# A change to a kernel

A Trainium2 kernel in raw Bass. Each change is traced through the code before it is run; then its result is given, and at the end why.

## The inputs

From the reference program:

~~~python
D_MODEL = 1024
BATCH = 1
SEQ = 1024
DEPTH = 1
DEC_BATCH = 8
DEC_SEQ = 4
PAST_LEN = 2048
PAGE_SIZE = 128
D_MIX = D_MODEL
D_SSM = D_MIX // 2
D_DIFF = D_MIX - D_SSM
P_SSM = 64
H_SSM = D_SSM // P_SSM
N_STATE = 128
SSM_GROUPS = 2
HEADS_PER_GROUP = H_SSM // SSM_GROUPS
CONV_W = 4
CONV_DIM = D_SSM + 2 * SSM_GROUPS * N_STATE
SSD_CHUNK = 128
DH_DIFF = 64
H_DIFF = D_DIFF // (2 * DH_DIFF)
Q_BLOCK = 128
N_BUCKETS = 32
REL_MAX_DIST = 128
N_KEYS = 128
N_EXPERTS = N_KEYS * N_KEYS
PEER_HEADS = 8
PEER_TOPK = 16
D_KEY = 256
PEER_BLOCK = 128
PLE_DIM = 256
IN_COLS = D_SSM + CONV_DIM + H_SSM + 3 * D_DIFF
SPLIT_AT = (D_SSM, D_SSM + CONV_DIM, D_SSM + CONV_DIM + H_SSM,
            D_SSM + CONV_DIM + H_SSM + D_DIFF, D_SSM + CONV_DIM + H_SSM + 2 * D_DIFF)
NEG_INF = -1e30
RMS_EPS = 1e-6
kernel_name = 'hybrid_ssd_diffattn_peer_step'
~~~

The reference program's inputs, by name, type and shape:

~~~text
x_prompt: float32 [1, 1024, 1024]
x_sample: float32 [8, 4, 1024]
cache_k: float32 [1, 160, 128, 4, 2, 64]
cache_v: float32 [1, 160, 128, 4, 128]
state_ssm: float32 [1, 8, 8, 64, 128]
state_conv: float32 [1, 8, 3, 1024]
page_table: int32 [8, 16]
p_prompt: float32 [1, 1, 1024, 256]
p_sample: float32 [1, 8, 4, 256]
g_mix: float32 [1, 1024]
w_in: float32 [1, 1024, 3080]
conv_w: float32 [1, 4, 1024]
conv_b: float32 [1, 1024]
dt_bias: float32 [1, 8]
a_log: float32 [1, 8]
d_skip: float32 [1, 8]
g_ssm_norm: float32 [1, 512]
lam_q1: float32 [1, 64]
lam_k1: float32 [1, 64]
lam_q2: float32 [1, 64]
lam_k2: float32 [1, 64]
g_diff_norm: float32 [1, 128]
rel_bias: float32 [32, 4]
w_out: float32 [1, 1024, 1024]
g_ffn: float32 [1, 1024]
w_query: float32 [1, 1024, 2048]
sub_keys: float32 [1, 2, 128, 128]
expert_u: float32 [1, 16384, 1024]
expert_v: float32 [1, 16384, 1024]
w_ple: float32 [1, 256, 1024]
w_ple_gate: float32 [1, 1024, 1024]
g_ple: float32 [1, 1024]
g_final: float32 [1024]
~~~

## The kernel

This version passes the check below. Parts that the changes do not touch are left out, as marked.

~~~python
import math
from contextlib import ExitStack
import concourse.bass as bass
from concourse import mybir
F32 = mybir.dt.float32
I32 = mybir.dt.int32
U32 = mybir.dt.uint32
ALU = mybir.AluOpType
ACT = mybir.ActivationFunctionType
AX_X = mybir.AxisListType.X
ds = bass.ds
P = 128
# ... lines 13 to 39 left out
PH, TOPK = 8, 16
# ... lines 41 to 89 left out
def project(nc, t, mid):
# ... lines 91 to 96 left out
    for c, (name, _) in enumerate(CHUNKS):
# ... lines 98 to 106 left out
        UNITS.append((c, name, "few", 0, 0))
# ... lines 108 to 129 left out
    with ExitStack() as ctx:
# ... lines 131 to 150 left out
        few = st.sb("few", [P, 2, P])
# ... lines 152 to 272 left out
        def unit(pe, n):
# ... lines 274 to 288 left out
            elif kind == "few":
# ... lines 290 to 314 left out
            else:
                taken(pe, unit_of("q", "few", 0))
# ... lines 317 to 463 left out
        def take_vector(dve, v, n):
# ... lines 465 to 468 left out
            if kind == "few":
# ... lines 470 to 474 left out
                elif name == "k":
                    v.did(dve.tensor_copy(few_qk[:, 1, :], bank[n % 2][:, 0:P]))
                    ins = dve.tensor_copy(few[:, slot, :], bank[n % 2][:, 0:P])
                else:
                    ins = dve.tensor_copy(few[:, slot, :], bank[n % 2][:, 0:P])
# ... lines 480 to 638 left out
        def few_tensor(pe, at):
# ... lines 640 to 683 left out
        def few_scalar(act, at):
            if at == 2:
                act.wait_ge(f_abs, 1)
                act.activation(f_ea[:], f_ea[:], ACT.Exp).then_inc(f_log, 1)
                act.wait_ge(f_log, 1)
                act.activation(f_ln[:], f_ea[:], ACT.Ln, bias=one[0:DEC]).then_inc(f_log, 1)
            elif at == 4:
                act.wait_ge(f_conv, 1)
                act.activation(f_xc, f_xw[:, 0, :], ACT.Silu).then_inc(f_act, 1)
                act.wait_ge(f_z_in, 32)
                act.activation(f_z, f_z, ACT.Silu).then_inc(f_gated, 1)
            elif at == 6:
                act.wait_ge(f_acs_up, 1)
                act.activation(f_dec[:], f_dec[:], ACT.Exp).then_inc(f_decays, 1)
                act.activation(f_eac[:], f_acs[:], ACT.Exp).then_inc(f_decays, 1)
                act.activation(f_et.rearrange("p b h -> p (b h)"), q_sm[:, 2 * HS:2 * HS + DEC_B * HS],
                               ACT.Exp).then_inc(f_decays, 1)
                act.wait_ge(f_less, 1)
                act.activation(f_el, f_el, ACT.Exp).then_inc(f_grown, 1)
            elif at == 7:
                act.wait_ge(f_turned, 1)
                act.activation(f_bcT, q_bc, ACT.Copy).then_inc(f_bc, 1)
            elif at == 10:
                act.wait_ge(f_y_up, 1)
                for i in range(G):
                    part = slice(i * HALF, (i + 1) * HALF)
                    act.activation(f_sq[:, part], f_y[:, part], ACT.Square, accum_out=f_ss[:, i:i + 1]).then_inc(f_squared, 1)
                act.wait_ge(f_squared, G)
                root(act, f_rs[:], f_ss[:], HALF, eps[0:DEC]).then_inc(f_rooted, 1)
# ... lines 713 to 716 left out
        def few_vector(dve, v, at):
# ... lines 718 to 796 left out
        with nc.Block() as block:
# ... lines 798 to 835 left out
            def _(pool):
                def rows_out(n):
# ... lines 838 to 842 left out
                    for q in range(4):
                        pool.dma_start(dst[at:at + DEC, c0 + q * P:c0 + (q + 1) * P],
                                       few[q * DEC:(q + 1) * DEC, slot, :]).then_inc(few_out[slot], 16)
# ... lines 846 to 853 left out
                for n in range(N):
# ... lines 855 to 857 left out
                    if kind == "few" and name != "q":
# ... lines 859 to 871 left out
                    if at is not None and at[1] == 3 and at[0]:
# ... lines 873 to 888 left out
            def _(act):
# ... lines 890 to 902 left out
                for n in range(N):
# ... lines 904 to 913 left out
                    if r is not None:
# ... lines 915 to 917 left out
                    elif UNITS[n][1:3] in (("x1", "few"), ("x0", "few")):
# ... lines 919 to 923 left out
                    if ssd_phase(n) is not None:
                        ssd_scalar(act, *ssd_phase(n))
                    if n >= FEW:
                        few_scalar(act, n - FEW)
                    if n == unit_of("k", "few", 0):
# ... lines 929 to 934 left out
            def _(dve):
# ... lines 936 to 949 left out
                for n in range(N):
# ... lines 951 to 955 left out
                    if n >= FEW + 8:
                        few_vector(dve, v, n - FEW)
                    take_vector(dve, v, n)
                    r = block_row(n)
                    if r is not None:
# ... lines 961 to 967 left out
                    if ssd_phase(n) is not None:
# ... lines 969 to 971 left out
                    if FEW <= n < FEW + 8:
                        few_vector(dve, v, n - FEW)
                few_vector(dve, v, N - FEW)
            @block.tensor
            def _(pe):
                pe.wait_ge(zeroed, 6)
                sum_tensor(pe, 0)
                for n in range(N):
# ... lines 980 to 990 left out
                    if ssd_phase(n) is not None:
# ... lines 992 to 996 left out
def lambdas(act, dve, v, lq, prod, sums, lam, ready, back):
    if dve is not None:
# ... lines 999 to 1447 left out
def experts(nc, t):
# ... lines 1449 to 1455 left out
    PAIRS = PH // 2
    TILES = NT
    LAST = NT - 1
    FULL = 4
# ... lines 1460 to 1462 left out
    FIRST_ROW = [GRP * min(k, FULL) for k in range(TILES)] + [GRP * FULL + 1]
    FIRST_U = [SLOTS * min(k, FULL) for k in range(TILES)] + [SLOTS * FULL + QUADS]
    BLOCKS = N_EXP // P
    BURST = 3
    ORDER = [2, 3, 1] + list(range(FULL, LAST))
    SMALL = VH - P * 2
    SMALL_RING = RING * 2 * D // SMALL
    def is_full(k):
        return k < FULL or k == LAST
    def tile_of(c):
        return next(k for k in range(TILES) if c < FIRST_CALL[k + 1])
    def place_of(c):
# ... lines 1475 to 1478 left out
        elif k < FULL or k == LAST:
            slot, size = (c - FIRST_CALL[1 if k < FULL else LAST]) % RING, 2 * D
        else:
            slot, size = (c - FIRST_CALL[FULL]) % SMALL_RING, SMALL
        return slot + (0 if is_full(k) else RING), slot * size, size
    def row_of(k, j):
        at = k - FULL
# ... lines 1486 to 1494 left out
    with ExitStack() as ctx:
# ... lines 1496 to 1548 left out
        (h_in, xT_a, xT_v, mT_a, mT_v, m_turned, h_parked, m_parked, mT_parked, m_in, aT_in, mT_in, h_dots, h_taken) = (
            st.sem(n) for n in ("h_in", "xT_a", "xT_v", "mT_a", "mT_v", "m_turned", "h_parked", "m_parked", "mT_parked",
                                "m_in", "aT_in", "mT_in", "h_dots", "h_taken"))
# ... lines 1552 to 1561 left out
        (turned, projected, h1_ready, squared, rooted, inverted, m_ready, scored, ranked,
         negated, grown, v_done, divided) = (
            st.sem(n) for n in (
                "turned", "projected", "h1_ready", "squared", "rooted", "inverted",
                "m_ready", "scored", "ranked", "negated", "grown", "v_done", "divided"))
        (few_in, few_turned, few_taken, few_projected, few_h1, few_squared, few_rooted, few_inverted, few_m, parked, few_scored,
         few_ranked, few_negated, few_grown, few_gates, few_idx, back_in) = (
            st.sem(n) for n in (
                "few_in", "few_turned", "few_taken", "few_projected", "few_h1", "few_squared", "few_rooted", "few_inverted",
                "few_m", "parked", "few_scored", "few_ranked", "few_negated", "few_grown", "few_gates",
# ... lines 1572 to 1605 left out
        def pause(steps):
            return (None for _ in range(steps))
        def quarter(j):
            return slice(j * SUB, (j + 1) * SUB)
        def groups_of(k):
            return GRP if k < FULL else 1 if k == LAST else 0
        def full_pair(q):
            return q if q < FIRST_PAIR[FULL] else q - FIRST_PAIR[LAST] + FIRST_PAIR[FULL]
        def after(*parts):
            for part in parts:
                yield from part
# ... lines 1617 to 1628 left out
        def h_row(c):
# ... lines 1630 to 1632 left out
            at = PLACES[c][1] + (0 if k - FULL < 2 else end - first - SUB)
# ... lines 1634 to 1649 left out
        def first_tensor(pe):
# ... lines 1651 to 1661 left out
            turn(pe, m).then_inc(m_turned, 1)
# ... lines 1663 to 1677 left out
        def first_scalar(act):
# ... lines 1679 to 1684 left out
            act.wait_ge(m_turned, 1)
            act.activation(aT[:, 0:4, :].rearrange("p k q -> p (k q)"), pt[0][:], ACT.Copy).then_inc(mT_a, 1)
            few_take(act, 1)
        def first_vector(dve):
# ... lines 1689 to 1696 left out
            dve.wait_ge(m_turned, 1)
# ... lines 1698 to 1712 left out
            dve.wait_ge(rooted, a + 1)
            dve.reciprocal(rs[:], rs[:]).then_inc(inverted, 1)
            dve.wait_ge(inverted, a + 1)
            dve.scalar_tensor_tensor(out=mix_of(a), in0=h1[:], scalar=rs[:], in1=g[:], op0=ALU.mult,
                                     op1=ALU.mult).then_inc(m_ready, 1)
        def ahead_sync(sp):
            def mix_load(a):
                k = ORDER[a - 1]
                if a == 1:
                    sp.wait_ge(copied, GRP)
                elif a > 2:
                    sp.wait_ge(m_turned, a - 1)
                    sp.wait_ge(m_parked, 16 * parked_m(a - 2))
                sp.dma_start(mix_of(a), t["mix"][k * P:(k + 1) * P, :]).then_inc(mix_in[(a + 1) % 2], 16)
            def h_load(a):
                k = ORDER[a - 1]
                if a == 1:
                    sp.wait_ge(seeded, 1)
                else:
                    sp.wait_ge(h_parked, 16 * (a - 1))
                    sp.wait_ge(m_ready, a)
                sp.dma_start(h1[:], t["x_all"][k * P:(k + 1) * P, :]).then_inc(h_in, 16)
            mix_load(1)
            mix_load(2)
            h_load(1)
# ... lines 1738 to 1743 stand in the diff
                if k < FULL:
                    sp.dma_start(t["park_m"][rows_k, :], mix_of(a)).then_inc(m_parked, 16)
                if a + 1 < LAST:
                    h_load(a + 1)
                sp.wait_ge(mT_a, a + 1)
                sp.wait_ge(mT_v, a + 1)
                if k >= FULL:
                    dst = t["park_mT"].rearrange("p (c q) -> p c q", q=4 * P)[:, :, (k - FULL) * P:(k - FULL + 1) * P]
                    sp.dma_start(dst, mT).then_inc(mT_parked, 16)
                elif k > 1:
                    sp.dma_start(t["park_aT"][(k - 2) * P:(k - 1) * P, :], mT.rearrange("p c q -> p (c q)")).then_inc(
                        mT_parked, 16)
                if a + 2 < LAST:
                    mix_load(a + 2)
        def parked_m(a):
            return sum(1 for k in ORDER[:a] if k < FULL)
        def parked_mT(a):
            return sum(1 for k in ORDER[:a] if k > 1)
        def ahead_tensor(pe):
            yield from pause(2)
            for a in range(1, LAST + 1):
                if a < LAST:
# ... lines 1766 to 1772 stand in the diff
                        pe.wait_ge(xT_v, a + 1)
                    else:
                        pe.wait_ge(h1_ready, 2 * a)
                    pe.wait_ge(m_ready, a)
                    turn(pe, mix_of(a - 1)).then_inc(m_turned, 1)
# ... lines 1778 to 1784 stand in the diff
                    pe.wait_ge(mT_a, a)
                    pe.wait_ge(mT_v, a)
                else:
                    pe.wait_ge(xT_a, a + 1)
                    pe.wait_ge(xT_v, a + 1)
                yield from out_project(pe, a, BURST)
                yield from pause(2)
# ... lines 1792 to 1802 stand in the diff
                    if ORDER[a - 2] == 1:
                        yield from pause(13)
                if a == LAST:
                    return
                yield from pause(8)
                square_scalar(act, a)
# ... lines 1809 to 1822 stand in the diff
                    if ORDER[a - 2] == 1:
                        yield from pause(13)
                if a == LAST:
                    return
                yield from pause(4)
                add_vector(dve, a, 0)
                yield from pause(3)
                add_vector(dve, a, 1)
                yield
        def take_turned(eng, a):
            eng.wait_ge(m_turned, a)
            if a > 2:
# ... lines 1835 to 1842 stand in the diff
                pe.wait_ge(aT_in, 16 * (k - 1))
            else:
                pe.wait_ge(mT_in, 16)
            pe.wait_ge(rows_a, FIRST_ROW[k])
            pe.wait_ge(rows_v, FIRST_ROW[k])
            done = 0
            for n in range(4):
                for c in range(KT):
                    if k == 1:
                        tokens_T = mT[:, c, :]
                    elif k < FULL:
                        tokens_T = aT[:, c, :]
                    else:
                        tokens_T = mT4[:, c, (k - FULL) * P:(k - FULL + 1) * P]
                    mm = pe.matmul(pk[n][:].rearrange("p j n -> p (j n)"), tokens_T, w2[:, c, n * 512:(n + 1) * 512],
                                   start=(c == 0), stop=(c == KT - 1))
                    if c == KT - 1:
                        mm.then_inc(scored, 1)
                    done += 1
                    if done % burst == 0:
                        yield from pause(every)
        def look_tensor(pe, k):
            if k == 1:
                yield from ahead_tensor(pe)
# ... lines 1867 to 1880 stand in the diff
                act.activation(gate_f[:, h, :], best[:, h, :], ACT.Exp, bias=neg[:, h:h + 1],
                               accum_out=total[:, h:h + 1]).then_inc(grown, 1)
                if h % 2:
                    yield
            yield from pause(4)
            act.wait_ge(divided, k)
            flat = gate_f[:].rearrange("p h k -> p (h k)")
            for j in range(GRP):
                for q in range(GRP):
                    act.activation(gate_cur[k % 2][quarter(q), j:SLOTS:GRP], flat[quarter(j), q:SLOTS:GRP], ACT.Copy).then_inc(gates_out, 1)
                    if q % 2:
                        yield
        def look_vector(dve, k, v):
            if k > 1:
                yield from pause(20)
            for n in range(PAIRS):
                dve.wait_ge(scored, 4 * k + n + 1)
                yield from search(dve, n, v, pk[n], ranked, PAIRS * k + n + 1, k - 1 if n == 0 else 0)
                if k > 1:
                    yield from pause(3)
            dve.tensor_scalar(neg[:], best[:, :, 0], -1.0, None, ALU.mult).then_inc(negated, 1)
            for j in range(GRP):
                for q in range(GRP):
                    dve.tensor_copy(idx_cur[k % 2][quarter(q), j:SLOTS:GRP],
                                    idx_f[quarter(j), q:SLOTS:GRP]).then_inc(idx_ready, 1)
                    if q % 2:
                        yield
            dve.wait_ge(grown, PH * k)
            v.step(dve.reciprocal(total[:], total[:]))
            dve.tensor_tensor(gate_f[:], gate_f[:], wide(total[:], [P, PH, TOPK]), ALU.mult).then_inc(divided, 1)
        def dense_tensor(pe):
# ... lines 1912 to 1928 left out
        def dense_scalar(act):
            step, lag = 0, 2
            for b in range(BLOCKS):
                at = (KT * (b + 1) - 1) // BURST + lag
                yield from pause(at - step)
                step = at
                act.wait_ge(h_dots, b + 1)
                if b >= 2:
                    act.wait_ge(h_out[b % 2], 16 * (b // 2))
                act.activation(h_buf[b % 2], pt[b % 2][:], ACT.Gelu).then_inc(h_taken, 1)
        def block_load(sp, b):
            if b >= 3:
                sp.wait_ge(h_dots, b - 2)
            sp.dma_start(block_buf[b % 3], t["uT"][b * P:(b + 1) * P, :].rearrange("p (c e) -> p c e", e=P)).then_inc(
                block_in[b % 3], 16)
        def block_store(sp, b):
            sp.wait_ge(h_taken, b + 1)
            dst = bass.AP(t["expert_vh"].tensor, b * P * VH, [[VH, P], [V_AT + D, 2], [1, V_AT]])
            sp.dma_start(dst, h_buf[b % 2].rearrange("p (a q) -> p a q", q=V_AT)).then_inc(h_out[b % 2], 16)
        def stored_out(sp, k):
            sp.wait_ge(out_v, k)
            sp.wait_ge(out_a, k)
            sp.dma_start(t["h2"][(k - 1) * P:k * P, :], work[:]).then_inc(stored, 16)
        def tokens_load(sp, k):
            sp.wait_ge(mT_parked, 16 * (LAST - 2))
            sp.wait_ge(projected, 2 * LAST)
            if k > 2:
# ... lines 1956 to 1966 stand in the diff
            sp.wait_ge(m_ready, LAST)
            if k > 1:
                sp.wait_ge(seeded, k)
            sp.dma_start(h1[:], t["park_h"][(k - 1) * P:k * P, :]).then_inc(h_in, 16)
        def search(dve, n, v, s, ranked, rank, freed):
            for j in range(4):
                v.did(dve.max(top[:, j, 0:8], s[:, j, :]))
            yield
            v.settle()
            for j in range(4):
                v.did(dve.match_replace(s_less[:, j, :], top[:, j, 0:8], s[:, j, :], NEG))
            yield
            v.settle()
            for j in range(4):
                v.did(dve.max(top[:, j, 8:16], s_less[:, j, :]))
            yield
            for j in range(4):
                v.did(dve.max_index(top_i[:, j, 0:8], top[:, j, 0:8], s[:, j, :]))
            yield
            v.settle()
            for j in range(4):
                v.did(dve.max_index(top_i[:, j, 8:16], top[:, j, 8:16], s_less[:, j, :]))
            yield
            for h in range(2):
                v.did(dve.tensor_tensor(cand[:, h], wide(top[:, 2 * h, :], [P, TOPK, TOPK]),
# ... lines 1992 to 2005 left out
            dve.max(best[:, 2 * n + 1, 8:16], cand_less[:, 1, :]).then_inc(ranked, 1)
            yield
            v.settle()
            dve.wait_ge(ranked, rank)
# ... lines 2010 to 2043 left out
                mm = pe.transpose(few_bank[:, c, :], m_few[:, c * P:(c + 1) * P], ident[0:DEC, 0:DEC])
            mm.then_inc(few_turned, 1)
        def few_take(act, k):
            act.wait_ge(few_turned, k + 1)
            act.activation(few_T[:], few_bank, ACT.Copy).then_inc(few_taken, 1)
        def few_project(pe):
            pe.wait_ge(few_taken, 1)
            for c in range(KT):
                for q in range(GRP):
                    mm = pe.matmul(acc[0][quarter(q), 0:D // GRP], few_T[:, c, :], wo[:, c, q * (D // GRP):(q + 1) * (D // GRP)],
                                   start=(c == 0), stop=(c == KT - 1), tile_position=(0, q * SUB))
            mm.then_inc(few_projected, 1)
        def few_add(dve):
            dve.wait_ge(few_projected, 1)
            for q in range(GRP):
                part = h1_few[:, q * (D // GRP):(q + 1) * (D // GRP)]
                dve.tensor_tensor(part, part, acc[0][quarter(q), 0:D // GRP], ALU.add).then_inc(few_h1, 1)
        def few_square(act):
            act.wait_ge(few_h1, GRP)
            act.activation(sq_few, h1_few, ACT.Square, accum_out=few_ssq).then_inc(few_squared, 1)
            act.wait_ge(few_squared, 1)
            root(act, few_rs, few_ssq, D, eps[0:DEC]).then_inc(few_rooted, 1)
        def few_norm(dve):
            dve.wait_ge(few_rooted, 1)
            dve.reciprocal(few_rs, few_rs).then_inc(few_inverted, 1)
            dve.wait_ge(few_inverted, 1)
# ... lines 2070 to 2076 stand in the diff
                                   w2[:, c, q * 512:(q + 1) * 512], start=(c == 0), stop=(c == KT - 1),
                                   tile_position=(0, q * SUB))
                if c == KT - 1:
# ... lines 2080 to 2100 stand in the diff
            for h in range(2):
                act.activation(flat[:, h, :], best[:, h, :], ACT.Exp, bias=neg[:, h:h + 1],
                               accum_out=total[:, h:h + 1]).then_inc(few_grown, 1)
        def first_found(dve, v, n):
            v.settle()
            dve.tensor_scalar(neg[:, 2 * n:2 * n + 2], best[:, 2 * n:2 * n + 2, 0], -1.0, None, ALU.mult).then_inc(negated0, 1)
            at, end = n * QUADS, (n + 1) * QUADS
            for j in range(GRP):
                for q in range(GRP):
                    dve.tensor_copy(idx_cur[0][quarter(q), at + j:end:GRP], idx_f[quarter(j), at + q:end:GRP]).then_inc(
                        idx0, 1)
                if j % 2:
                    yield
        def first_divide(dve, v, n):
            two = slice(2 * n, 2 * n + 2)
            dve.wait_ge(grown0, 2 * (n + 1))
            v.step(dve.reciprocal(total[:, two], total[:, two]))
            dve.tensor_tensor(gate_f[:, two], gate_f[:, two], wide(total[:, two], [P, 2, TOPK]), ALU.mult).then_inc(
                divided0, 1)
        def first_grow(act, n):
            act.wait_ge(ranked, n + 1)
            act.wait_ge(negated0, n + 1)
            for h in range(2 * n, 2 * n + 2):
                act.activation(gate_f[:, h, :], best[:, h, :], ACT.Exp, bias=neg[:, h:h + 1],
                               accum_out=total[:, h:h + 1]).then_inc(grown0, 1)
        def first_gates(act, n):
            act.wait_ge(divided0, n + 1)
            flat = gate_f[:].rearrange("p h k -> p (h k)")
            at, end = n * QUADS, (n + 1) * QUADS
            for j in range(GRP):
                for q in range(GRP):
                    act.activation(gate_cur[0][quarter(q), at + j:end:GRP], flat[quarter(j), at + q:end:GRP],
                                   ACT.Copy).then_inc(gates0, 1)
                yield
        def rest_vector(dve, v):
            for n in range(1, PAIRS):
                dve.wait_ge(scored, n + 1)
                for step, _ in enumerate(search(dve, n, v, pk[n], ranked, n + 1, 0)):
                    if n >= 2 and step == 6:
                        first_divide(dve, v, n - 1)
# ... lines 2141 to 2147 stand in the diff
                first_grow(act, n)
# ... lines 2149 to 2155 stand in the diff
        def fold_out(eng, c):
            if c in (1, 3):
                eng.wait_ge(fold_taken[1], c // 2 + 1)
            else:
                eng.wait_ge(fold_taken[0], c // 2 + 1 if c < 4 else c - 1)
        def fold_queries(pe, first, last):
            for c in range(first, last):
                if c % 4 == 0:
                    pe.wait_ge(wq_in[c // 4], 16)
                if c == 0:
                    pe.wait_ge(keys_in, 32)
                elif c == 1:
                    pe.wait_ge(few_h1, GRP)
                else:
                    fold_out(pe, c - 2)
                if c == 5:
                    pe.wait_ge(few_taken, 2)
                for j in range(KT):
                    mm = pe.matmul(fold_bank(c)[j // 4][:, j % 4 * P:(j % 4 + 1) * P] if c % 2 else fold_bank(c)[j // 4][:, j % 4, :],
                                   wqT[:, c, j * P:(j + 1) * P], keysT[:, c % 2, :], start=True, stop=True)
                mm.then_inc(folded, 1)
        def fold_take(eng, copy, half, cs):
            for c in cs:
                eng.wait_ge(folded, c + 1)
                cols = slice(c * KEYS, (c + 1) * KEYS)
# ... lines 2181 to 2292 left out
        def end_tensor(pe, j):
# ... lines 2294 to 2307 left out
            yield from pause(5)
# ... lines 2309 to 2334 left out
            yield from pause(SLOT - 16)
        def end_scalar(act, begun, closed):
            if begun is not None:
# ... lines 2338 to 2345 left out
            if closed is not None:
# ... lines 2347 to 2355 left out
            yield from pause(4)
            if begun is not None:
# ... lines 2358 to 2362 left out
            yield from pause(4)
            if closed is not None:
# ... lines 2365 to 2367 left out
                act.wait_ge(e_squared, j + 2 if begun is not None else j + 1)
# ... lines 2369 to 2373 left out
            yield from pause(SLOT - 8)
        def end_vector(dve, begun, closed):
            yield from pause(6)
            if closed is not None:
# ... lines 2378 to 2388 left out
            yield from pause(1 if closed is not None else 3)
            if begun is not None:
# ... lines 2391 to 2396 left out
            yield from pause(5)
            if closed is not None:
# ... lines 2399 to 2409 left out
            yield from pause(SLOT - 14)
# ... lines 2411 to 2472 left out
            dve.wait_ge(e_rooted2, LAST + 1)
            dve.reciprocal(rs2[j], rs2[j]).then_inc(e_inverted2, 1)
            dve.wait_ge(e_inverted2, LAST + 1)
            dve.wait_ge(few_g2_in, 16 * GRP)
            dve.scalar_tensor_tensor(out=few_y, in0=h3_few, scalar=rs2[j], in1=few_g2, op0=ALU.mult, op1=ALU.mult).then_inc(
                y_up, 1)
        def ends(part, eng, k):
            yield from pause(4)
            if k == LAST - 1:
                for j in range(LAST - 1):
                    yield from part(eng, j, j - 1 if j else None)
            else:
                yield from part(eng, LAST - 1, LAST - 2)
                yield from part(eng, None, LAST - 1)
        def ends_tensor(pe, k):
            yield from pause(4)
            for j in range(LAST - 1) if k == LAST - 1 else (LAST - 1,):
                yield from end_tensor(pe, j)
        def scale_gate(act):
            act.wait_ge(gate_in, 32)
            act.wait_ge(g1_in, 16)
            act.activation(same_token.rearrange("p (q t) -> p q t", q=GRP), pick_row[:].unsqueeze(1).to_broadcast([P, GRP, SUB]),
                           ACT.Copy).then_inc(same_up, 1)
            for c in range(KT):
                act.activation(wg[:, c, :], wg[:, c, :], ACT.Copy, scale=g1[:, c:c + 1]).then_inc(scaled_in, 1)
# ... lines 2498 to 2504 stand in the diff
            def _(sp):
                sp.dma_start(m[:], t["mix"][0:P, :]).then_inc(mix_in[1], 16)
                sp.dma_start(h1[:], t["x_all"][0:P, :]).then_inc(h_in, 16)
                sp.dma_start(m_few, t["mix"][SEQ:SEQ + DEC, :]).then_inc(few_in, 16)
                sp.dma_start(h1_few, t["x_all"][SEQ:SEQ + DEC, :]).then_inc(few_in, 16)
                sp.dma_start(g[:], spread(t["g_ffn"])).then_inc(g_in, 16)
                for c in range(2):
                    sp.dma_start(keysT[:, c, :], t["keysT"][:, c, :]).then_inc(keys_in, 16)
                sp.wait_ge(wo_in, 16 * KT)
                for n in range(4):
                    src = t["w_queryT"][4 * n * P:4 * (n + 1) * P, :].rearrange("(c p) d -> p c d", p=P)
                    sp.dma_start(wqT[:, 4 * n:4 * n + 4, :], src).then_inc(wq_in[n], 16)
                sp.dma_start(pick_row[:], t["pick_row"]).then_inc(consts, 16)
                sp.wait_ge(few_h1, GRP)
                sp.dma_start(t["park"][0:DEC, :], h1_few).then_inc(parked, 16)
                sp.wait_ge(few_m, 1)
                sp.dma_start(t["park"][DEC:2 * DEC, :], m_few).then_inc(parked, 16)
                ahead_sync(sp)
                rows_load(sp, 1)
                tokens_load(sp, 2)
                sp.wait_ge(mT_parked, 16 * (LAST - 2))
                sp.wait_ge(projected, 2 * LAST)
                sp.dma_start(mT4.rearrange("p c q -> p (c q)"), t["park_mT"]).then_inc(mT_in, 16)
                for b in range(3):
                    block_load(sp, b)
                starts = {(k - 1) * SLOTS * BURST // KT: k for k in range(1, FULL)}
# ... lines 2531 to 2539 left out
                for k in range(FULL, LAST):
# ... lines 2541 to 2561 left out
            def _(pool):
                pool.iota(iota_i, pattern=[[1, TOPK]], base=0, channel_multiplier=0).then_inc(iota_up, 1)
                fold_out(pool, 2 * PH - 1)
                for k in range(TILES):
# ... lines 2566 to 2569 left out
                    for i in range(TILE_CALLS[k]):
# ... lines 2571 to 2573 left out
                        if c == FIRST_CALL[1] + RING - 1:
                            pool.wait_ge(m_parked, 16 * (FULL - 1))
                            pool.wait_ge(mT_parked, 16 * (LAST - 2))
                            pool.wait_ge(m_turned, LAST)
                        if c == FIRST_CALL[FULL]:
                            for n in range(2):
                                pool.wait_ge(h_out[n], 16 * BLOCKS // 2)
                        if freed_by(c) is not None:
                            pool.wait_ge(v_used, freed_by(c) // PAIR + 1)
                        slot, at, _ = PLACES[c]
                        index = bass.IndirectOffsetOnAxis((idx_cur[k % 2] if k < LAST else idx_few)[:, i:i + 1], 0)
                        if is_full(k):
                            pool.indirect_dma_start(ring_flat[:, at:at + 2 * D], None, t["expert_uv"], index).then_inc(
                                came[slot], 16)
                        else:
                            first, end = row_of(k, i % GRP)
                            pool.indirect_dma_start(ring_flat[:, at:at + end - first], None, t["expert_vh"], index,
                                                    element_offset=first).then_inc(came[slot], 16)
            @block.scalar
            def _(act):
                act.dma_start(ident[:], t["ident"]).then_inc(ident_in, 16)
                for k in range(KT):
                    act.dma_start(wo[:, k, :], t["w_out"][k * P:(k + 1) * P, :]).then_inc(wo_in, 16)
                act.wait_ge(set_up, 2)
                first_scalar(act)
                fold_take(act, lambda out, src: act.activation(out, src, ACT.Copy), 0, range(4, 2 * PH))
                first_grow(act, 0)
                for j in range(GRP):
                    rows_scalar(act, 0, j)
                for _ in first_gates(act, 0):
                    pass
                act.wait_ge(consts, 16)
                dense = dense_scalar(act)
                for k in range(TILES):
                    if k == 0:
                        sides = [ahead_scalar(act), after(rest_scalar(act), look_scalar(act, 1))]
# ... lines 2610 to 2616 stand in the diff
                    else:
                        act.wait_ge(few_gates, 1)
                    for q in range(FIRST_PAIR[k], end):
                        i = (q - FIRST_PAIR[k]) * PAIR
                        if is_full(k):
                            f = full_pair(q)
                            half = f % HALVES
                            if k == 0 and i % QUADS == 0:
                                act.wait_ge(gates0, GRP * GRP * (i // QUADS + 1))
                            act.wait_ge(u_used, PAIR * (f + 1))
                            act.activation(act_out[:, half, :], dots[:, half, :], ACT.Gelu).then_inc(gelu_done, 1)
                            act.wait_ge(gelu_done, f + 1)
                            for p in range(PAIR):
                                act.activation(coef[:, half, p:p + 1], act_out[:, half, p:p + 1], ACT.Copy,
                                               scale=(gate_cur[k % 2] if k < LAST else gate_few)[:, i + p:i + p + 1]).then_inc(coef_ready, 1)
                            if q >= HALVES:
                                act.wait_ge(v_used, q + 1 - HALVES)
                            act.wait_ge(coef_ready, PAIR * (f + 1))
                            for p in range(PAIR):
                                ins = act.activation(diag[:, q % HALVES, p, :], pick_row[:], ACT.Copy, scale=coef[:, half, p:p + 1])
                            ins.then_inc(diag_ready, 1)
                        for _ in range(PAIR):
                            for side in sides:
                                next(side, None)
                        if k and q == FIRST_PAIR[k]:
                            out_scalar(act, k - 1)
                        if k + 1 < TILES and q + 2 >= end:
                            if k + 1 < LAST:
                                for side in sides:
                                    if side is not dense or k == FULL - 1:
# ... lines 2647 to 2651 left out
                    for side in sides:
                        if side is not dense:
                            for _ in side:
                                pass
                out_scalar(act, LAST)
                last_scalar(act)
            @block.vector
            def _(dve):
                v = Tally(dve, v_done)
                dve.memset(eps[:], EPS).then_inc(set_up, 1)
                dve.wait_ge(iota_up, 1)
                dve.tensor_copy(iota[:], iota_i).then_inc(set_up, 1)
                dve.wait_ge(g_in, 16)
                dve.wait_ge(set_up, 2)
                first_vector(dve)
                dve.wait_ge(scored, 1)
                for _ in search(dve, 0, v, pk[0], ranked, 1, 0):
                    pass
                for _ in first_found(dve, v, 0):
                    pass
                rest = rest_vector(dve, v)
                first_divide(dve, v, 0)
                for j in range(GRP):
                    rows_vector(dve, 0, j)
                for k in range(TILES):
# ... lines 2677 to 2683 stand in the diff
                    if FULL <= k < LAST:
                        dve.wait_ge(gates_out, GRP * GRP * k)
                    for i in range(n):
                        c = FIRST_CALL[k] + i
                        q = c // PAIR
                        if is_full(k):
                            f = full_pair(q)
                            j = i % groups_of(k)
                            if i < groups_of(k):
                                dve.wait_ge(rows_a, FIRST_ROW[k] + j + 1)
                                dve.wait_ge(rows_v, FIRST_ROW[k] + j + 1)
                            landed(dve, c)
                            if f >= HALVES and c % PAIR == 0:
                                dve.wait_ge(gelu_done, f + 1 - HALVES)
                            u = keys_row(c)
                            dve.tensor_tensor_reduce(out=u, in0=u, in1=rows[:, j, :], scale=1.0, scalar=0.0, op0=ALU.mult,
                                                     op1=ALU.add,
                                                     accum_out=dots[:, f % HALVES, c % PAIR:c % PAIR + 1]).then_inc(u_used, 1)
                        else:
                            landed(dve, c)
                            if c % PAIR == 0:
                                dve.wait_ge(v_used, q + 1 - HALVES)
                            ins = dve.scalar_tensor_tensor(out=diag[:, q % HALVES, c % PAIR, :], in0=h_row(c),
                                                           scalar=gate_cur[k % 2][:, i:i + 1], in1=pick_row[:],
                                                           op0=ALU.mult, op1=ALU.mult)
                            if c % PAIR:
                                ins.then_inc(diag_v, 1)
                        if i + GRP == n and k + 1 < LAST:
                            for side in sides:
# ... lines 2713 to 2718 left out
                        for side in sides:
# ... lines 2720 to 2722 left out
                    for side in sides:
# ... lines 2724 to 2728 left out
            def _(pe):
                pe.wait_ge(ident_in, 16)
                first_tensor(pe)
                dense = dense_tensor(pe)
                for k in range(TILES):
                    sides = beside(k, lambda n: look_tensor(pe, n), few_tensor(pe), lambda n: ends_tensor(pe, n), dense)
# ... lines 2735 to 2755 left out
                    for q in range(FIRST_PAIR[k], FIRST_PAIR[k + 1]):
                        if is_full(k):
                            pe.wait_ge(diag_ready, full_pair(q) + 1)
                        else:
                            pe.wait_ge(diag_v, q - FIRST_PAIR[FULL] + 1)
# ... lines 2761 to 2775 left out
                        for _ in range(PAIR):
                            for side in sides:
                                next(side, None)
                        if last == 2 and k + 1 < LAST:
                            for side in sides:
                                if side is not dense or k == FULL - 1:
                                    for _ in side:
                                        pass
                            if k + 1 < FULL:
# ... lines 2785 to 2787 left out
                    for side in sides:
                        if side is not dense:
# ... lines 2790 to 2793 left out
_SCRATCH = {
# ... lines 2795 to 2797 left out
    "park_h": ((PT - 1) * P, D), "park_m": (3 * P, D), "park_aT": (2 * P, D), "park_mT": (P, KT * 4 * P),
# ... lines 2799 to 2883 left out
~~~

## The check

Each version is built for the chip and then run in the instruction-level simulator with its race detector on. The run must end, and the outputs must be finite and agree with the reference within bounds. A version can fail by a data race, a semaphore race, a deadlock, NaN or inf, wrong values, a read of memory that it has not written, or a refusal by the build. The simulator fills memory that was never written with NaN and refuses most reads of bytes that still belong to an earlier tile.

## Change 1, to the kernel above

~~~diff
--- before.py
+++ after.py
@@ -1738,6 +1738,10 @@
             for a in range(1, LAST):
                 k = ORDER[a - 1]
                 rows_k = slice((k - 1) * P, k * P)
+                if a == LAST - 1:
+                    sp.wait_ge(m_turned, LAST - 1)
+                    sp.wait_ge(m_parked, 16 * (FULL - 1))
+                    sp.dma_start(m[:], t["park_m"][0:P, :]).then_inc(m_in, 16)
                 sp.wait_ge(h1_ready, 2 * (a + 1))
                 sp.dma_start(t["park_h"][rows_k, :], h1[:]).then_inc(h_parked, 16)
                 sp.wait_ge(m_ready, a + 1)
@@ -1766,7 +1770,7 @@
                     pe.wait_ge(mix_in[(a + 1) % 2], 16 * (a // 2 + 1))
                     pe.wait_ge(h1_ready, 2 * a)
                     turn(pe, mix_of(a)).then_inc(turned, 1)
-                yield from pause(3)
+                yield from pause(2)
                 if a > 1:
                     if a < LAST:
                         pe.wait_ge(xT_a, a + 1)
@@ -1778,7 +1782,7 @@
                     if ORDER[a - 2] == 1:
                         yield from pause(2)
                         yield from score_tensor(pe, 1, BURST, 1)
-                yield from pause(3)
+                yield from pause(2)
                 if a == LAST:
                     return
                 if a > 1:
@@ -1792,11 +1796,11 @@
         def ahead_scalar(act):
             yield from pause(4)
             for a in range(1, LAST + 1):
-                yield from pause(3)
+                yield from pause(2)
                 if a < LAST:
                     act.wait_ge(turned, a + 1)
                     act.activation(aT[:, 0:4, :].rearrange("p k q -> p (k q)"), pt[0][:], ACT.Copy).then_inc(xT_a, 1)
-                yield from pause(3)
+                yield from pause(2)
                 if a > 1:
                     take_turned(act, a)
                     act.activation(mT[:, 0:4, :].rearrange("p k q -> p (k q)"), pt[0][:], ACT.Copy).then_inc(mT_a, 1)
@@ -1809,14 +1813,14 @@
         def ahead_vector(dve):
             yield from pause(4)
             for a in range(1, LAST + 1):
-                yield from pause(2)
+                yield
                 if a > 1:
                     norm_vector(dve, a - 1)
                 yield
                 if a < LAST:
                     dve.wait_ge(turned, a + 1)
                     dve.tensor_copy(aT[:, 4:8, :].rearrange("p k q -> p (k q)"), pt[1][:]).then_inc(xT_v, 1)
-                yield from pause(3)
+                yield from pause(2)
                 if a > 1:
                     take_turned(dve, a)
                     dve.tensor_copy(mT[:, 4:8, :].rearrange("p k q -> p (k q)"), pt[1][:]).then_inc(mT_v, 1)
@@ -1835,8 +1839,9 @@
                 eng.wait_ge(mT_parked, 16 * parked_mT(a - 2))
         def score_tensor(pe, k, burst, every):
             pe.wait_ge(ranked, PAIRS * k)
+            if k == FULL + 2:
+                pe.wait_ge(few_ranked, 1)
             if k == 1:
-                pe.wait_ge(few_ranked, 1)
                 pe.wait_ge(mT_a, 1 + ORDER.index(1) + 1)
                 pe.wait_ge(mT_v, 1 + ORDER.index(1) + 1)
             elif k < FULL:
@@ -1867,14 +1872,14 @@
             else:
                 yield from pause(2)
                 yield from score_tensor(pe, k, 1, 2)
-            yield from pause(4 if k == 1 else 50)
+            yield from pause(4 if k == 1 else 50 if k < FULL else 26)
             if k < FULL:
                 pe.wait_ge(ranked, PAIRS * (k + 1))
                 pe.wait_ge(m_in, 16 * k)
                 copy_rows(pe, k, (0, 1))
             yield
         def look_scalar(act, k):
-            yield from pause(58 if k == 1 else 84)
+            yield from pause(49 if k == 1 else 84)
             act.wait_ge(ranked, PAIRS * (k + 1))
             act.wait_ge(negated, k)
             for h in range(PH):
@@ -1956,11 +1961,8 @@
                 sp.wait_ge(scored, 4 * k)
             sp.dma_start(aT[:].rearrange("p c q -> p (c q)"), t["park_aT"][(k - 2) * P:(k - 1) * P, :]).then_inc(aT_in, 16)
         def rows_load(sp, k):
-            if k == 1:
-                sp.wait_ge(m_turned, LAST)
-            elif k < FULL:
+            if 1 < k < FULL:
                 sp.wait_ge(copied, FIRST_ROW[k])
-            if k < FULL:
                 sp.wait_ge(m_parked, 16 * (FULL - 1))
                 sp.dma_start(m[:], t["park_m"][(k - 1) * P:k * P, :]).then_inc(m_in, 16)
             sp.wait_ge(h_parked, 16 * (LAST - 1))
@@ -2070,7 +2072,7 @@
             dve.scalar_tensor_tensor(out=m_few, in0=h1_few, scalar=few_rs, in1=g[0:DEC], op0=ALU.mult,
                                      op1=ALU.mult).then_inc(few_m, 1)
         def few_tensor(pe):
-            pe.wait_ge(ranked, 1)
+            pe.wait_ge(ranked, PAIRS * (FULL + 2))
             for c in range(KT):
                 for q in range(GRP):
                     mm = pe.matmul(pk[0][quarter(q)].rearrange("p j n -> p (j n)"), few_T[:, c, :],
@@ -2080,21 +2082,21 @@
                     mm.then_inc(few_scored, 1)
                 yield
         def few_vector(dve, v):
+            yield from pause(12)
             dve.wait_ge(few_scored, 1)
             for step, _ in enumerate(search(dve, 0, v, pk[0], few_ranked, 1, 0)):
-                if step == 6:
-                    first_divide(dve, v, PAIRS - 1)
                 if step not in (3, 8):
                     yield
             v.settle()
             dve.tensor_copy(idx_few[:], idx_f[:, 0:QUADS]).then_inc(few_idx, 1)
             dve.tensor_scalar(neg[:, 0:2], best[:, 0:2, 0], -1.0, None, ALU.mult).then_inc(few_negated, 1)
-            yield from pause(5)
+            yield from pause(3)
             dve.wait_ge(few_grown, 2)
             v.step(dve.reciprocal(total[:, 0:2], total[:, 0:2]))
             flat = gate_few[:].rearrange("p (h k) -> p h k", h=2)
             dve.tensor_tensor(flat, flat, wide(total[:, 0:2], [P, 2, TOPK]), ALU.mult).then_inc(few_gates, 1)
         def few_scalar(act):
+            yield
             act.wait_ge(few_ranked, 1)
             act.wait_ge(few_negated, 1)
             flat = gate_few[:].rearrange("p (h k) -> p h k", h=2)
@@ -2141,7 +2143,9 @@
                     if step not in (3, 8):
                         yield
                 yield from first_found(dve, v, n)
-            yield from few_vector(dve, v)
+            yield from pause(4)
+            first_divide(dve, v, PAIRS - 1)
+            yield from pause(4)
         def rest_scalar(act):
             yield from pause(12)
             for n in range(1, PAIRS):
@@ -2149,7 +2153,6 @@
                 yield from pause(6)
                 yield from first_gates(act, n)
                 yield from pause(3)
-            few_scalar(act)
         wqT = ring[:].rearrange("p r d -> p (r d)").rearrange("p (c d) -> p c d", d=D)
         def fold_bank(c):
             return (pk[2], pk[3]) if c % 2 == 0 else acc
@@ -2498,7 +2501,9 @@
                 yield
         def beside(k, look, few, end, dense):
             if k == 0:
-                return [look(1), few] if few is not None else [look(1)]
+                return [look(1)]
+            if k == FULL:
+                return [after(look(k + 1), few)]
             return [look(k + 1) if k + 1 < LAST else end(k)] + ([dense] if k < FULL else [])
         with nc.Block() as block:
             @block.sync
@@ -2610,7 +2615,7 @@
                     elif k == LAST - 1:
                         sides = [scale_gate(act), ends(end_scalar, act, k)]
                     else:
-                        sides = beside(k, lambda n: look_scalar(act, n), None, lambda n: ends(end_scalar, act, n), dense)
+                        sides = beside(k, lambda n: look_scalar(act, n), few_scalar(act), lambda n: ends(end_scalar, act, n), dense)
                     end = FIRST_PAIR[k + 1]
                     if k < LAST:
                         act.wait_ge(gates_out, GRP * GRP * k)
@@ -2677,7 +2682,7 @@
                     if k == 0:
                         sides = [ahead_vector(dve), after(rest, look_vector(dve, 1, v))]
                     else:
-                        sides = beside(k, lambda n: look_vector(dve, n, v), None, lambda n: ends(end_vector, dve, n), iter(()))
+                        sides = beside(k, lambda n: look_vector(dve, n, v), few_vector(dve, v), lambda n: ends(end_vector, dve, n), iter(()))
                     n = TILE_CALLS[k]
                     if k == FULL:
                         dve.wait_ge(consts, 16)
~~~

### Trace

1. Hunks in order.
 - `ahead_sync` gains, at `a == LAST - 1`, waits on `m_turned` and `m_parked` and a load of `park_m[0:P]` into `m`, `m_in` +16.
 - `ahead_tensor`, `ahead_scalar` and `ahead_vector` each lose two pause steps per trip.
 - `score_tensor` moves the `few_ranked` wait from k == 1 to k == FULL+2.
 - `look_tensor` pauses 26 for k >= FULL. `look_scalar(1)` pauses 49, not 58.
 - `rows_load` drops the k == 1 load and its `m_turned` wait.
 - `few_tensor` waits on `ranked`, PAIRS*(FULL+2). `few_vector` and `few_scalar` change pauses; `first_divide(PAIRS-1)` moves to `rest_vector`.
 - `few_scalar` leaves `rest_scalar`. `beside` runs few at k == FULL, touching `pk[0]`, `best`, `neg`, `total`, `idx_few`, `gate_few`.

2. Constants. `park_mT` holds four tiles, so LAST = 8, FULL = 4, and ORDER = [2,3,1,4,5,6,7]. PAIRS = 4, KT = 8, PAIR = 2. Taking SLOTS = PH*TOPK = 128, tiles 0 to 7 have 128 calls, 64 pairs.

3. Early load of `m`: can it overwrite a live mix tile? The even `a` use `m` (`mix_in[1]` serves a = 0). The last even tile is a = 6, turned in trip 7 by `turn(pe, mix_of(a - 1))`, which is `m_turned` 7. The new wait is LAST-1 = 7. Tile a = 7 sits in the other buffer. ORDER[5] = 6 is not parked from `m`, and three parks give `m_parked` 48, the value awaited. Closed.

4. Does dropping `m_turned` LAST from `rows_load(1)` free anything too soon? `h1` is guarded by `m_ready` LAST. Later SP loads wait for `mT_parked` 96, whose last store follows `mT_a` 8 and `mT_v` 8, both behind `m_turned` 8. `m_in` counts stay 16, 32, 48, one load each, the second behind `copied`. The order holds by other waits.

5. `score_tensor(1)` no longer waits `few_ranked`. Who else uses `pk[0]` then? Only search n = 0 of tile 0, covered by `ranked` 4. Few now writes `pk[0]` after `ranked` 24, which is tile 5's fourth search (PAIRS*5+4). The next writer is `score_tensor(6)`, run in tile 5, and it waits `few_ranked` 1. `few_ranked` comes after every read of `pk[0]` in search. No bank conflict.

6. Shared scratch in the new place. `few_vector` follows `look_vector(5)`, which waited `grown` 40, so ScalarE's reads of `best` and `neg` are over. `few_scalar` follows `look_scalar(5)`, which waited `divided` 5, so the read of `total` is over before its accumulators write. `look_vector(6)` follows few's wait for `few_grown` 2. `few_T[:]` must survive until tile 4: the printed writers are only `few_take` 0 and 1; its allocation is left out.

7. Could interleaving deadlock? DVE takes one step per call as far as printed (the step lines are partly left out): step s comes after call s-1. ScalarE and PE take two per pair: step s needs calls of pair (s-1)//2. Let Y be search's yields, partly unseen. In the passing version tile 0's `grown` is awaited after 3Y + (Y+3) + 4Y + 8 yields, so after call 8Y+11. ScalarE's last `grown` was at step 51+58+4 = 113, pair 56, needing call 113. The passing code therefore requires Y >= 13.

8. New tile 0. DVE awaits `grown` after 3Y+8+4Y+8 yields, call 7Y+16, which is 107 at Y = 13. ScalarE's last `grown` is at step 51+49+4 = 104, pair 51, needing call 103. It fits with a little more room than before.

9. `first_divide(3)` comes at DVE step 3Y+5 = 44, after call 43. `first_grow(3)` is at ScalarE step 12+26+1 = 39, pair 19, call 39. Its `negated0` 4 is issued at DVE step 38. Then `first_gates(3)` at step 45 meets `divided0` 4, in time for `gates0` at pair 48.

10. Tile 1's scores in tile 0. DVE awaits `scored` 5 at step 3Y+9 = 48, after call 47. ORDER[2] = 1, so PE scores in trip a = 4 and needs `mT_a` 4 and `mT_v` 4. Both takes are at step 4+36+4+1 = 45: DVE after call 44, ScalarE in pair 22, needing call 45. PE itself gets there around step 40 to 45, and its third burst holds matmul 8. All need at most call 47.

11. Ahead trips: `norm_vector(1)` is now at DVE step 18, after call 17. `square_scalar(1)` is at ScalarE step 4+2+2+8+1 = 17, pair 8, needing call 17. This is exact but sufficient, and trips shift by 12 on both engines. After the `pause(13)`, at a = 5, it is step 78 (pair 38, call 77) against DVE call 78. Last: a = 7, ScalarE step 102, call 101, against DVE call 102. `add_vector` at steps 13 and 16 follows PE's bursts at about 9 and 12. PE loses the same two steps, so its lead over the others per trip keeps its form.

12. Tile 4, the tight place. PE: 2 + 64 + 26 + 1 = 93 yields, so few begins at step 94 and its last group, with `few_scored`, is at step 101, pair 50. That pair needs `diag_v` from call 101. DVE awaits `few_scored` after 40+4Y+12 yields, call 52+4Y, which is 104 at Y = 13. Calls through 101 are therefore issued, and PE reaches it. At Y = 12 this would hang, but step 7 excludes that.

13. PE's wait for `ranked` 24 at step 94 meets DVE step 38+3Y = 77. ScalarE in tiles 4 to 7 has no per-pair work (`is_full` is false), so `few_scalar` can wait for `few_ranked` freely. DVE then awaits `few_grown` near step 120, before the drain at call 124.

14. `few_scored` increments once, at c = KT-1 after the four quarters; PE matmuls complete in program order, as the Trainium skill's TensorE page states, so it covers all four. Each quarter's `start` clears bits per bank and quadrant by the PSUM page, so quarters do not disturb each other.

15. Consumers: at LAST, ScalarE waits `few_gates`. The pool's wait for `few_idx` is in left-out lines, and nothing in the diff touches it. The few generators passed to `beside` for other k are never started.

16. Weighing: no certain fault was found. The riskiest new access is few's write of `pk[0]` in tile 4, closed by `pe.wait_ge(ranked, PAIRS * (FULL + 2))` and by `few_ranked` at k == FULL+2. The remaining doubt is the step budget of tiles 0 and 4 and the unseen allocation of `few_T`. The forecast is a pass.

Verdict before the run: it passes the check (chance of passing: 80 in 100).

### Result

The version passed the check. It also gave the right result on a Trainium2 chip.

## Why change 1 passed

A near version deadlocked:

~~~text
DeadlockException: Deadlock detected!
simulate(): machine quiescent with 49 timeline(s) still parked — deadlock:
  core 0 I-11751: parked on SemWait { wait: SyncWait { sync_type: semaphore, id: 126, ant_name: Some("ex_v_used"), wait_mode: sem_ge_imm, wait_value: Some(306), wait_reg: None }, receive_overhead_ns: 8 }
  core 0 I-16593: parked on SemWait { wait: SyncWait { sync_type: semaphore, id: 179, ant_name: Some("ex_few_ranked"), wait_mode: sem_ge_imm, wait_value: Some(1), wait_reg: None }, receive_overhead_ns: 4 }
[cut]
~~~

From that version to this one:

~~~diff
--- before.py
+++ after.py
@@ -2083,5 +2083,5 @@
                 yield
         def few_vector(dve, v):
-            yield from pause(6)
+            yield from pause(12)
             dve.wait_ge(few_scored, 1)
             for step, _ in enumerate(search(dve, 0, v, pk[0], few_ranked, 1, 0)):
~~~

The change could most easily break in tile FULL (4), where few's scores run on the tensor queue between that tile's pairs. The rule comes from the code: each engine's queue is in order, so the vector engine must not wait for `few_scored` before it has issued the rows whose `diag_v` the tensor engine needs to reach the matmul that raises `few_scored`.

With Y as the yields of `search`, the tensor engine spends 2 + 64 + 26 + 1 = 93 steps and raises `few_scored` at step 101, in pair 50, which needs calls 100 and 101. The vector engine waits after call 20 + 4(Y + 3) + 8 + 12 = 52 + 4Y, which is 104 at Y = 13. `yield from pause(12)` keeps this right.

With `pause(6)` the wait comes after call 98. Call 99, which raises `diag_v` for pair 49, is then never issued. The tensor engine stops at pair 49, global pair 256 + 49 = 305, so `ex_v_used` stays at 305. The message's wait for 306 matches, likely the Pool's ring wait. The wait for `ex_few_ranked` 1 is likely `few_scalar`. The vector engine's own wait is not among the printed lines of the message.

The trace in hindsight. Step 12 decided it: the wait after call 104 against the need for call 101. Recounted, steps 7 to 11 hold: 8Y + 11 against 113, 7Y + 16 = 107 against 103, and 17, 77 and 101 for the squares. Step 7's "Y >= 13" was inferred because part of `search` is left out. The near run confirms it: Y = 14 would put its wait after call 102 and would not hang there, and Y = 13 gives exactly 306. Step 10's "around step 40 to 45" and step 11's tensor-engine lead rested on the left-out `out_project`; step 6 left `few_T`'s allocation open, and step 15 the Pool's `few_idx` wait. The simulator pass settles these for the check, and the chip gave the right result.

To carry over. When work is moved into another tile of interleaved in-order queues, count the steps on each engine and check that the consumer's wait comes after the last call the producer needs to reach its increment. Where part of a count is hidden, the passing code's own waits can bound it.
